# A change to a kernel

A Trainium2 kernel in raw Bass. Each change is traced through the code before it is run; then its result is given, and at the end why.

## The inputs

From the reference program:

~~~python
D_MODEL = 1024
BATCH = 1
SEQ = 512
DEPTH = 2
N_A_LAYERS = DEPTH // 2
N_B_LAYERS = DEPTH - N_A_LAYERS
HEAD_DIM = 64
RWKV_HEADS = D_MODEL // HEAD_DIM
DECAY_LORA = 64
AAA_LORA = 64
GATE_LORA = 160
ATTN_HEADS = D_MODEL // HEAD_DIM
KV_HEADS = 4
GROUP = ATTN_HEADS // KV_HEADS
WINDOW = 128
BLOCK = 128
D_FF = 2816
CONV_WIDTH = 3
RMS_EPS = 1e-6
GN_EPS = 64e-5
NEG_INF = -1e30
CHUNK = 64
Q_BLOCK = 128
N_BUCKETS = 32
MAX_DISTANCE = 128
A_HEADS = 4
A_HEAD_DIM = 64
A_V_DIM = 2 * A_HEAD_DIM
A_WIDTH = A_HEADS * A_V_DIM
B_HEADS = 8
B_HEAD_DIM = 64
B_WIDTH = B_HEADS * B_HEAD_DIM
IDX_HEADS = 8
IDX_DIM = 64
TOPK_MAX = 256
BIAS_HEADS = A_HEADS + B_HEADS
L0_WIDTH = A_WIDTH + B_WIDTH
L0_SIZES = (A_HEADS * 2 * A_HEAD_DIM, A_HEADS * 2 * A_HEAD_DIM, A_WIDTH,
            B_WIDTH, B_HEAD_DIM, B_HEAD_DIM,
            IDX_HEADS * IDX_DIM, IDX_DIM, IDX_HEADS,
            L0_WIDTH)
L0_COLS = sum(L0_SIZES)
C_HEADS = 16
C_NOPE = 64
C_ROPE = 32
C_V = 64
def setup_inputs(seed=0):
    out = dict(first_inputs(seed))
    for name, value in second_inputs(seed + 1).items():
        if name != "x":
            out[name + "_2"] = value
    return out
def setup_inputs(seed=0):
    import zlib
    import numpy as np
    out = dict(_drawn_inputs(seed))
    spreads = {}
    factors = {'w_decay1': 8.0,
     'w_decay2': 8.0,
     'sinks': 8.0,
     'conv_b': 3.357,
     'rel_bias_2': 3.871,
     'e_norm_2': 8.0,
     'e_lam_q1_2': 8.0,
     'e_lam_k1_2': 8.0,
     'e_lam_q2_2': 8.0,
     'e_lam_k2_2': 8.0,
     'e_subln_2': 8.0,
     'o_norm_2': 8.0,
     'o_q_norm_2': 8.0,
     'o_kv_norm_2': 8.0,
     'final_norm_2': 2.829}
    for name, (base, spread) in spreads.items():
        noise = np.random.default_rng([zlib.crc32(name.encode()), seed]).standard_normal(out[name].shape)
        drawn = base * np.exp(spread * noise) if base else spread * noise
        out[name] = __import__('jax').numpy.asarray(drawn.astype(out[name].dtype))
    for name, factor in factors.items():
        out[name] = (out[name] * factor).astype(out[name].dtype)
    return out
~~~

## The kernel

This version passes the check below. Parts that the changes do not touch are left out, as marked.

~~~python
from contextlib import ExitStack
import numpy as np
import concourse.bass as bass
from concourse import mybir
F32 = mybir.dt.float32
ALU = mybir.AluOpType
ACT = mybir.ActivationFunctionType
AX = mybir.AxisListType
P = 128
T = 512
D = 1024
KT = D // P
DFF = 2816
FT = DFF // P
HD = 64
CH = 64
NC = T // CH
PAIRS = D // (2 * HD)
# ... lines 19 to 41 left out
def consts_rwkv():
# ... lines 43 to 45 left out
    gram = np.concatenate([strict, upto], 1)
    eye = np.tile(np.eye(CH), (2, 1))
    parts = {
        "ident": np.eye(P), "ones": np.ones((P, P)), "head_ones": two_heads(np.ones((CH, CH))),
        "gram_mask": np.concatenate([gram, gram], 1),
        "first_t": np.tile(level_mask(1).T, (2, 1)),
        "levels": np.concatenate([np.tile(level_mask(2 ** k), (2, 1)) for k in range(6)], 1),
# ... lines 53 to 56 left out
def consts_attn():
# ... lines 58 to 65 left out
    trig[HD:HD + 32] = np.tile(np.cos(ang), (2, 1))
# ... lines 67 to 72 left out
    at, n = {}, 0
    for name, a in parts.items():
        at[name] = (n, a.shape[1])
        n += a.shape[1]
    return at, np.concatenate([np.asarray(a, np.float32) for a in parts.values()], 1)
CR_AT, CR = packed(consts_rwkv())
# ... lines 79 to 99 left out
        self.sem, self.names, self.next = sem, names, 0
        self.index = {n: i for i, n in enumerate(names)}
        assert len(self.index) == len(names)
    def at(self, turn, name):
        return turn * len(self.names) + (self.index[name] + 1)
    def done(self, instruction, name):
        assert self.names[self.next % len(self.names)] == name, (self.names[self.next % len(self.names)], name)
        self.next += 1
        instruction.then_inc(self.sem, 1)
class Kernel:
    def __init__(self, nc, ctx, ins, out):
        self.nc, self.ins, self.out, self.ctx = nc, ins, out, ctx
        self.arena = ctx.enter_context(nc.sbuf_tensor("arena", [P, ARENA], F32))
        self.ps = ctx.enter_context(nc.psum_tensor("banks", [P, 8, T], F32))
# ... lines 114 to 123 left out
    def at(self, off, *shape):
        n = int(np.prod(shape))
        assert off + n <= ARENA, (off, shape)
        v = self.arena[:, off:off + n]
        return v if len(shape) == 1 else v.rearrange(
            "p (a b) -> p a b", a=shape[0]) if len(shape) == 2 else v.rearrange(
            "p (a b c) -> p a b c", a=shape[0], b=shape[1])
# ... lines 131 to 136 left out
    def const(self, at, name):
        o, n = at[name]
        return self.arena[:, CONST0 + o:CONST0 + o + n]
# ... lines 140 to 153 left out
class Norm:
# ... lines 155 to 162 left out
    def tensor(self, pe, squares, ones, bank, tiles=KT):
        n = self.turn["pe"]
        self.turn["pe"] += 1
        for t in range(KT):
            by = self.dve if t % 2 else self.act
            pe.wait_ge(by.sem, by.at(n, f"square{t}"))
# ... lines 169 to 177 left out
    def scalar(self, act, source, squares, bank, root, eps, tiles=KT):
        n = self.turn["act"]
        self.turn["act"] += 1
        for t in range(0, KT, 2):
            if t:
                act.wait_ge(self.pe.sem, self.pe.at(n, f"sum{t - 2}"))
# ... lines 184 to 188 left out
        act.wait_ge(self.pe.sem, self.pe.at(n, f"sum{KT - 1}"))
        self.act.done(act.activation(root[:, 0:QB], self.k.ps[:, bank, 0:QB], ACT.Sqrt, bias=eps, scale=1.0 / (tiles * P)),
                      "root")
    def vector(self, dve, root, squares, outs, tiles=KT):
        n = self.turn["dve"]
        self.turn["dve"] += 1
        V = self.dve
        def own(name):
            dve.wait_ge(V.sem, V.at(n, name))
        source = outs[0][1]
        for t in range(1, KT, 2):
            if t > 1:
                dve.wait_ge(self.pe.sem, self.pe.at(n, f"sum{t - 2}"))
# ... lines 202 to 220 left out
        for out, source, g, spare in outs:
            for t in range(tiles):
# ... lines 223 to 228 left out
                if t >= 1:
                    dve.wait_ge(self.scaled, self.total - 1)
                    dve.tensor_tensor(out[:, t - 1, :], out[:, t - 1, :], spare[:, t - 1, :], ALU.add)
            if spare is not None:
                dve.wait_ge(self.scaled, self.total)
                dve.tensor_tensor(out[:, tiles - 1, :], out[:, tiles - 1, :], spare[:, tiles - 1, :], ALU.add)
# ... lines 235 to 237 left out
NAMES = ["TH", "TA", "BL", "SG", "CS", "K", "SQ", "INV", "KKN", "K2", "BN", "RK", "R", "V", "KC", "BC", "G0", "G1", "BON0", "BON1",
         "VT", "BT", "KTM", "TI", "Y", "YSQ"]
DEC0 = TILE0 + len(NAMES) * T
AR0 = DEC0 + NC * (CH + 1)
GA0 = AR0 + 2 * NC * P
XZ0 = GA0 + NC * 256
SM0 = XZ0 + 2 * T
# ... lines 245 to 261 stand in the diff
TAIL_ACT = ["y", "y_square", "y_root"]
TAIL_DVE = ["y_var", "y_inverse", "y_r0", "y_r1", "y_r2", "y_r3", "normed", "biased", "gated"]
class TimeMix:
    def __init__(self, k):
        self.k = k
        self.dense_pe = Steps(k.sem("mix_projected"), DENSE)
        self.side_pe = Steps(k.sem("mix_side_summed"), SIDE)
        self.turned_pe = Steps(k.sem("mix_turned"), TURNED)
        self.turned_act = Steps(k.sem("mix_turned_copied"), TURNED)
        self.early_act = Steps(k.sem("mix_early_act"), EARLY_ACT)
        self.early_dve = Steps(k.sem("mix_early_dve"), EARLY_DVE)
        self.level_pe = Steps(k.sem("mix_level_pe"), LEVEL_PE)
        self.level_dve = Steps(k.sem("mix_level_dve"), LEVEL_DVE)
        self.scan_pe = Steps(k.sem("mix_scan_pe"), SCAN_PE)
# ... lines 276 to 278 left out
        self.tail_act = Steps(k.sem("mix_tail_act"), TAIL_ACT)
        self.tail_dve = Steps(k.sem("mix_tail_dve"), TAIL_DVE)
# ... lines 281 to 284 left out
        at = k.at
        self.xr, self.xk, self.xv = at(X0, KT, T), at(XK0, KT, T), at(XV0, KT, T)
        self.xx = at(TILE0, KT, T)
        self.hw, self.hg0, self.hg1 = at(HW0, T), at(HW0 + T, T), at(HW0 + 2 * T, T)
        self.t = {n: at(TILE0 + i * T, T) for i, n in enumerate(NAMES)}
        self.dec = at(DEC0, NC, CH + 1)
        self.ar = [at(AR0 + i * NC * P, NC, P) for i in range(2)]
        self.ga = at(GA0, NC, 256)
        self.xz = at(XZ0, 2 * T).rearrange("p (g w c t) -> p g w c t", g=2, w=2, c=4)
        self.ti = self.t["TI"].rearrange("p (c t) -> p c t", c=NC)
        self.rhs, self.u, self.faded = (at(SM0 + i * CH, CH) for i in range(3))
        self.s = [at(SM0 + (3 + i) * CH, CH) for i in range(2)]
        small = SM0 + 5 * CH
        self.last = at(small, NC)
        self.key_root, self.key_var, self.y_root, self.y_var = (at(small + 8 + i * 8, 8) for i in range(4))
# ... lines 300 to 305 stand in the diff
    def hidden_tensor(self, pe):
        k, ps = self.k, self.k.ps
        pe.wait_ge(k.landed[0], 16)
        for n, x in enumerate((self.xr, self.xk)):
            pe.wait_ge(self.mixed, n + 1)
            for t in range(KT):
                ins = pe.matmul(ps[:, 0, :], k.ring[0][:, (n * KT + t) * P:(n * KT + t + 1) * P], x[:, t, :],
# ... lines 313 to 325 left out
        ps = self.k.ps
# ... lines 327 to 336 left out
    def mixes(self, dve):
# ... lines 338 to 345 left out
        for n, (i, out) in enumerate(zip((1, 4, 5, 0, 2, 3), outs + outs)):
            if n >= 3:
                dve.wait_ge(self.hid_pe, n - 2)
            for t in range(KT):
                dve.scalar_tensor_tensor(out[:, t, :], self.xx[:, t, :], k.vec("mu", t + i * KT), k.h[:, t, :], ALU.mult,
                                         ALU.add)
# ... lines 352 to 355 left out
    def dense_tensor(self, pe, n, first, end):
        k, ps, A = self.k, self.k.ps, self.early_act
        slot, D_ = n % 2, self.dense_pe
        ring = k.ring[slot]
        def w(b):
            return ring[:, b * P:b * P + P]
        def since(n, name):
            if n >= 0:
                pe.wait_ge(A.sem, A.at(n, name))
        for j in range(first, end):
            if j < 8:
# ... lines 367 to 372 stand in the diff
                if j == 7:
# ... lines 374 to 383 stand in the diff
                if t == 0:
                    since(n, "key_square")
                ins = pe.matmul(ps[:, 4, :], w(t), self.xr[:, t, :], start=t == 0, stop=t == 7)
                if t == 7:
                    D_.done(ins, "r")
            elif j < 25:
                t = j - 17
                if t == 0:
                    since(n, "w")
                ins = pe.matmul(ps[:, 5, :], w(16 + t), self.xv[:, t, :], start=t == 0, stop=t == 7)
                if t == 7:
                    D_.done(ins, "v")
            elif j == 25:
                since(n, "a")
                pe.matmul(ps[:, 6, :], w(25), self.hg0, start=True, stop=False)
            else:
                D_.done(pe.matmul(ps[:, 6, :], w(26)[0:32], self.hg1[0:32], start=False, stop=True), "g")
# ... lines 401 to 406 left out
    def token_spread(self, pe, bank, factors):
        for b in range(QB):
            for h, rows in enumerate(self.HEADS):
                ins = pe.matmul(self.k.ps[rows, bank, b * P:b * P + P],
                                factors[:, 2 * b + h:2 * b + h + 1].broadcast_to([P, HD]), self.ident, start=b == 0,
                                stop=b == QB - 1)
        return ins
    def key_sum_tensor(self, pe, n):
        pe.wait_ge(self.early_act.sem, self.early_act.at(n, "key_square"))
        self.side_pe.done(self.token_sums(pe, 3, self.t["SQ"]), "key_sum")
    def key_spread_tensor(self, pe, n):
        pe.wait_ge(self.early_dve.sem, self.early_dve.at(n, "key_r3"))
        self.side_pe.done(self.token_spread(pe, 3, self.key_root), "key_spread")
    def bonus_tensor(self, pe, n):
# ... lines 421 to 453 stand in the diff
            pe.wait_ge(self.scan_dve.sem, self.scan_dve.at(n - 1, f"u{NC - 1}"))
        for c in range(NC):
# ... lines 456 to 472 stand in the diff
        self.tail_pe.done(self.token_spread(pe, 6, self.y_root), "spread")
    def levels_tensor(self, pe, n, fill):
        ps, S, V = self.k.ps, self.level_pe, self.level_dve
# ... lines 476 to 507 stand in the diff
        pe.wait_ge(lv.sem, lv.at(n, f"XZ{LEVELS[-1]}_1"))
        S.done(inputs(0), "rhs0")
        for c in range(NC):
            cols = slice(c * CH, c * CH + CH)
# ... lines 512 to 539 stand in the diff
            fill(2 * c + 1)
    def tensor(self, pe):
        self.dense_tensor(pe, 0, 0, 13)
# ... lines 543 to 558 stand in the diff
                    if i == 1:
                        self.key_sum_tensor(pe, n + 1)
                    if i == 7:
                        self.key_spread_tensor(pe, n + 1)
            self.opening_tensor(pe, n)
            if more:
                self.dense_tensor(pe, n + 1, 0, 3)
            self.levels_tensor(pe, n, level_fill)
# ... lines 567 to 569 left out
    def early_scalar(self, act, n, names):
        k, ps, t = self.k, self.k.ps, self.t
        A, D_, V, S = self.early_act, self.dense_pe, self.early_dve, self.side_pe
# ... lines 573 to 575 left out
        for name in names:
# ... lines 577 to 590 left out
            elif name == "blend":
                act.wait_ge(A.sem, A.at(n, "a"))
# ... lines 593 to 605 left out
            elif name == "r":
                since(V, n - 1, "r_decayed")
                ins = act.activation(t["R"], ps[:, 4, :], ACT.Copy)
            elif name == "v":
                since(self.level_dve, n - 1, "bonus")
                since(self.turned_pe, n - 1, "V")
                ins = act.activation(t["V"], ps[:, 5, :], ACT.Copy)
            elif name == "g":
                since(self.tail_dve, n - 2, "gated")
                ins = act.activation(t[f"G{n % 2}"], ps[:, 6, :], ACT.Copy)
# ... lines 616 to 622 stand in the diff
        if n:
            act.wait_ge(V.sem, V.at(n - 1, "normed"))
        A.done(act.activation(self.t["Y"], self.k.ps[:, 7, :], ACT.Copy), "y")
        A.done(act.activation(self.t["YSQ"], self.k.ps[:, 7, :], ACT.Square), "y_square")
    def y_root_scalar(self, act, n):
        act.wait_ge(self.tail_pe.sem, self.tail_pe.at(n, "var"))
        self.tail_act.done(act.activation(self.y_root, self.k.ps[:, 6, 0:8], ACT.Sqrt, bias=self.k.eps_gn, scale=1.0 / HD),
                           "y_root")
    def faded_scalar(self, act, n, c):
        act.wait_ge(self.scan_dve.sem, self.scan_dve.at(n, f"state{c - 1}"))
        self.scan_act.done(act.activation(self.faded, self.s[c % 2], ACT.Copy, scale=self.last[:, c:c + 1]), f"faded{c}")
    def scalar(self, act):
        self.early_scalar(act, 0, EARLY_ACT)
        for n in range(PAIRS):
            more = n + 1 < PAIRS
# ... lines 638 to 655 left out
    def early_vector(self, dve, n, names):
        k, ps, t, A, V, S = self.k, self.k.ps, self.t, self.early_act, self.early_dve, self.side_pe
        by_chunk, ar = self.by_chunk, self.ar[n % 2]
        r, v = self.key_root, self.key_var
        def own(name):
            dve.wait_ge(V.sem, V.at(n, name))
        def ready(name):
            dve.wait_ge(A.sem, A.at(n, name))
# ... lines 664 to 666 left out
        for name in names:
# ... lines 668 to 699 left out
                ins = dve.tensor_tensor(t["KC"], t["K2"], t["INV"], ALU.mult)
# ... lines 701 to 708 left out
                ins = dve.scalar_tensor_tensor(t["BC"], t["BN"], 0.5, t["INV"], ALU.mult, ALU.mult)
            elif name == "a_decayed":
                since(self.scan_pe, n - 2, f"y{NC - 1}")
                ins = dve.scalar_tensor_tensor(ar[:, :, 0:CH], by_chunk(t["KKN"]), -1.0, self.dec[:, :, 0:CH], ALU.mult, ALU.mult)
            elif name == "rk":
                ready("r")
                since(S, n - 1, "bonus")
                ins = dve.scalar_tensor_tensor(t["RK"], t["R"], k.vec("r_k", n), t["K2"], ALU.mult, ALU.mult)
            elif name == "r_decayed":
                ins = dve.tensor_tensor(ar[:, :, CH:P], by_chunk(t["R"]), self.dec[:, :, 1:CH + 1], ALU.mult)
            V.done(ins, name)
    def opening_vector(self, dve, n):
        k, ps, S, V = self.k, self.k.ps, self.level_pe, self.level_dve
        x, z = self.xz[:, :, 0, :, :], self.xz[:, :, 1, :, :]
        every = [P, 2, 4, CH]
        def over(a):
            return a.unsqueeze(1).unsqueeze(1).broadcast_to(every)
        def in_halves(a):
# ... lines 727 to 751 stand in the diff
        for lv in LEVELS:
# ... lines 753 to 769 stand in the diff
        V.done(dve.tensor_copy(self.last, self.dec[:, :, CH:CH + 1].rearrange("p c t -> p (c t)")), "lasts")
        dve.wait_ge(V.sem, V.at(n, "lasts"))
        for c in range(NC):
            last = self.last[:, c:c + 1]
            dve.wait_ge(S.sem, S.at(n, f"rhs{c}"))
            V.done(dve.tensor_copy(self.rhs, ps[:, 0, 0:CH]), f"rhs{c}")
            fill(3 * c)
            dve.wait_ge(S.sem, S.at(n, f"u{c}"))
            V.done(dve.tensor_copy(self.u, ps[:, 1, 0:CH]), f"u{c}")
            fill(3 * c + 1)
            if c < NC - 1:
                dve.wait_ge(S.sem, S.at(n, f"state{c}"))
                if c:
                    dve.wait_ge(self.scan_act.sem, self.scan_act.at(n, f"faded{c}"))
                    ins = dve.scalar_tensor_tensor(self.s[(c + 1) % 2], ps[:, 2, 0:CH], last, self.faded, ALU.mult, ALU.add)
# ... lines 785 to 788 left out
    def tail_vector(self, dve, n, names):
        k, ps, t, V = self.k, self.k.ps, self.t, self.tail_dve
        r, v = self.y_root, self.y_var
        def own(name):
            dve.wait_ge(V.sem, V.at(n, name))
        for name in names:
            if name == "y_var":
                dve.wait_ge(self.tail_act.sem, self.tail_act.at(n, "y_root"))
# ... lines 797 to 821 left out
    def vector(self, dve):
# ... lines 823 to 827 left out
        for n in range(PAIRS):
            more = n + 1 < PAIRS
            def level_fill(lv):
                if n and lv in in_levels:
                    self.tail_vector(dve, n - 1, in_levels[lv])
                if more and lv == 5:
                    self.early_vector(dve, n + 1, ["sigmoid"])
# ... lines 835 to 872 left out
    def slab(self, pe, name, i, s, source, tiles=2, kt=KT, ready=None):
# ... lines 874 to 967 left out
    for n, (kind, _) in enumerate(BRIDGES):
# ... lines 969 to 991 left out
class Bridge:
# ... lines 993 to 1013 left out
    def sum_tensor(self, pe, n, which):
        bank = self.banks[n][0]
# ... lines 1016 to 1021 left out
    def spread_tensor(self, pe, n, which):
        bank = self.banks[n][1]
        r, _ = self.factors(which)
# ... lines 1025 to 1032 left out
    def root_scalar(self, act, n, which):
        r, _ = self.factors(which)
        act.wait_ge(self.pe.sem, self.pe.at(0, f"{n}.sum{which}"))
# ... lines 1036 to 1045 left out
    def scalar(self, act, n):
        k, lin, D_ = self.k, self.lin, self.dve
        kind, name = BRIDGES[n]
        base = BASE[name]
        if kind == "post":
            for m in range(KT):
                act.wait_ge(lin.summed, base + m + 1)
                act.activation(self.o[n][:, m, :], k.ps[:, m % 4, :], ACT.Copy)
                if m >= 3:
                    act.wait_ge(D_.sem, D_.at(0, f"{n}.a{m - 2}"))
                act.activation(self.sq[m % 2] if m else self.ss, k.ps[:, m % 4, :], ACT.Square).then_inc(lin.copied, 1)
            self.root_scalar(act, n, 1)
        for m in range(KT):
            if kind == "post":
                act.wait_ge(D_.sem, D_.at(0, f"{n}.x{m}"))
# ... lines 1061 to 1069 left out
    def own(self, dve, n, name):
        dve.wait_ge(self.dve.sem, self.dve.at(0, f"{n}.{name}"))
# ... lines 1072 to 1090 left out
    def vector(self, dve, n, loaded=None):
# ... lines 1092 to 1112 left out
        else:
            for m in range(KT):
                dve.wait_ge(lin.summed, base + m + 1)
                dve.tensor_tensor(k.x[:, m, :], k.x[:, m, :], k.ps[:, m % 4, :], ALU.add).then_inc(lin.copied, 1)
# ... lines 1117 to 1126 left out
class ConvUp:
# ... lines 1128 to 1134 left out
    def slab(self, pe, layer, i, s, source, ready=None, between=None):
# ... lines 1136 to 1188 left out
    def tap_vector(self, dve, layer, i, j, conv):
# ... lines 1190 to 1192 left out
        for tap, shift in ((1, 1), (0, 2)):
            dve.scalar_tensor_tensor(conv[j][:, shift:T], k.ps[:, UP + j, 0:T - shift], k.vec("conv", col + tap),
                                     conv[j][:, shift:T], ALU.mult, ALU.add).then_inc(self.taps, 1)
# ... lines 1196 to 1266 left out
class Attend:
    def __init__(self, k, name, parts):
        self.k = k
        self.couples = [(part, n, b) for part in parts for n in range(part.pairs) for b in range(QB)]
        self.count = len(self.couples)
        self.scored, self.turned, self.summed = (Steps(k.sem(f"{name}_{e}"), ["x"]) for e in ("scored", "turned", "summed"))
        self.exped, self.copied = (Steps(k.sem(f"{name}_{e}"), ["x"]) for e in ("exped", "copied"))
        self.masked, self.added, self.eased, self.scaled = (
            Steps(k.sem(f"{name}_{e}"), ["x"]) for e in ("masked", "added", "eased", "scaled"))
        self.group, self.final, self.ease, self.add = [], [], [], []
# ... lines 1277 to 1319 left out
    def turned_tensor(self, pe, c):
        for g, bank, heads in self.units(c):
            pe.wait_ge(self.scaled.sem, self.scaled.at(self.final[c] + (0 if self.couples[c][0].diff else heads[-1]), "x"))
            if c:
                pe.wait_ge(self.copied.sem, self.copied.at(max(x for x, y, _ in self.units(c - 1)), "x"))
            o = 0
            for w in heads:
                p = self.weights(c, w)
                for i in range(p.shape[1] // P):
                    ins = pe.transpose(self.k.ps[:, bank, o:o + P], p[:, i * P:i * P + P], self.ident)
                    o += P
            self.turned.done(ins, "x")
    def values_tensor(self, pe, c, free):
# ... lines 1333 to 1339 left out
        cols = slice(b * P, b * P + P)
# ... lines 1341 to 1352 left out
    def tensor(self, pe, ready, project, free, more=None):
# ... lines 1354 to 1364 left out
        for g, bank, heads in self.units(c):
# ... lines 1366 to 1390 left out
    def masks_vector(self, dve, c, sinks=None):
        part, n, b = self.couples[c]
        scale = -(96 ** -0.5) if part.latent else -1.0
        for w in range(2):
            raw = self.raw(c, w)
            wide = raw.shape[1]
            source = self.k.ps[:, w, 0:wide]
# ... lines 1398 to 1405 left out
            first, second = part.addend(n, w, b, wide)
            if second is not None:
                self.added.done(dve.tensor_tensor(raw, source, first, ALU.add), "x")
                dve.wait_ge(self.added.sem, self.added.at(self.add[c] + w, "x"))
                source, first = raw, second
# ... lines 1411 to 1427 left out
    def vector(self, dve, more, sinks=None, lam=None):
# ... lines 1429 to 1467 left out
class Window:
# ... lines 1469 to 1471 left out
        self.kd, self.vt = k.at(KD0, 4, T), k.at(VT0, QB, 256)
# ... lines 1473 to 1512 left out
    def kv_scalar(self, act, bridge):
        k = self.k
        r, _ = bridge.factors(2)
# ... lines 1516 to 1525 left out
    def tensor(self, pe, bridge):
        Q, A = self.queries, self.attend
# ... lines 1528 to 1534 left out
    def scalar(self, act):
        Q, A = self.queries, self.attend
        def more(s):
            Q.step_scalar(act, s, A)
            if s % 4 == 1 and s > 4:
                n = s // 4 - 1
                act.wait_ge(A.summed.sem, A.summed.at(4 * n + 3, "x"))
# ... lines 1542 to 1548 left out
class Second:
    def __init__(self, k, norm, lin, bridge):
# ... lines 1551 to 1566 left out
        self.lat_pe = Steps(k.sem("latent_norm_summed"), ["sum", "spread"])
# ... lines 1568 to 1581 left out
        self.norm_pe = Steps(k.sem("even_norm_summed"), [f"sum{n}" for n in range(4)] + [f"spread{n}" for n in range(4)])
# ... lines 1583 to 1586 left out
        self.qt, self.kt = [k.at(QT0 + i * T, T) for i in range(4)], [k.at(KT0 + i * T, T) for i in range(4)]
# ... lines 1588 to 1596 left out
    def even_in_tensor(self, pe):
        k, lin, name = self.k, self.lin, "e_in"
        lin.tensor_after(pe, name, self.bridge, 3, 1)
        ring, slot = lin.landed_tensor(pe, name, 2)
# ... lines 1601 to 1612 left out
        for j in range(6, 20):
            if j % 2 == 0:
                ring, slot = lin.landed_tensor(pe, name, j // 2)
            lin.tile_tensor(pe, name, j, ring, j % 2, slot,
                            fill=(lambda: self.logits_tensor(pe, self.between(j)[0])) if self.between(j) else None)
            for c in self.between(j)[1:]:
                self.logits_tensor(pe, c)
        for j in range(20, 28):
            s, b = (j - 20) // 4, j % 4
            if b == 0:
                ring, slot = lin.landed_tensor(pe, name, 10 + s)
# ... lines 1624 to 1632 left out
    def logits_tensor(self, pe, c):
# ... lines 1634 to 1652 left out
    def even_in_scalar(self, act):
        lin, name = self.lin, "e_in"
        act.wait_ge(lin.copied, 4 + BASE[name] + 4)
        for j in (4, 5):
            act.wait_ge(lin.summed, BASE[name] + j + 1)
            act.activation(self.vw[:, 2 * j - 8:2 * j - 6, :],
                           self.k.ps[:, j % 4, 0:144].rearrange("p (b n) -> p b n", b=2), ACT.Copy).then_inc(lin.copied, 1)
# ... lines 1660 to 1671 left out
        lin, bridge, name, V = self.lin, self.bridge, "e_in", self.index_dve
# ... lines 1673 to 1708 left out
    def bias_out(self, act):
        act.wait_ge(self.setup_act, 1)
        act.dma_start(bass.AP(self.scratch.ap().tensor, 0, [[P * 641, 12], [641, P], [1, 640]]),
                      self.line[0:12, :].unsqueeze(1).broadcast_to([12, P, 640])).then_inc(self.scratch_stored, 16)
# ... lines 1713 to 1752 left out
    def even_tensor(self, pe):
        k, Q, A = self.k, self.queries, self.even
# ... lines 1755 to 1760 left out
        def more(s):
# ... lines 1762 to 1782 left out
    def even_scalar(self, act):
        k, Q, A = self.k, self.queries, self.even
        def more(s):
            Q.step_scalar(act, s, A)
            n = s // 4 - 1
            if s % 4 == 1 and 0 <= n < 4:
                act.wait_ge(A.summed.sem, A.summed.at(4 * n + 3, "x"))
                self.norm_act.done(act.activation(self.oc[:, n, :], k.ps[:, 4, :], ACT.Copy), f"copy{n}")
                if n >= 2:
                    act.wait_ge(self.norm_pe.sem, self.norm_pe.at(0, f"sum{n - 2}"))
# ... lines 1793 to 1798 left out
    def even_vector(self, dve):
        k, A, V = self.k, self.even, self.norm_dve
        def own(name):
            dve.wait_ge(V.sem, V.at(0, name))
# ... lines 1803 to 1805 left out
        def more(s):
# ... lines 1807 to 1809 left out
            if s % 4 == 1 and pair >= 4:
                dve.wait_ge(A.summed.sem, A.summed.at(4 * pair + 3, "x"))
# ... lines 1812 to 1826 left out
        A.vector(dve, more, lam=self.lam)
    def odd_in_tensor(self, pe):
        k, lin, name = self.k, self.lin, "o_in"
        lin.tensor_after(pe, name, self.bridge, 4, 1)
        for j in range(4, 14):
            if j % 2 == 0:
                ring, slot = lin.landed_tensor(pe, name, j // 2)
# ... lines 1834 to 1839 left out
        ring, slot = lin.landed_tensor(pe, name, 7)
# ... lines 1841 to 1851 left out
        k, V = self.k, self.lat_dve
# ... lines 1853 to 1858 left out
    def latent_spread_tensor(self, pe):
        k, V = self.k, self.lat_dve
        r, _ = self.factors()
# ... lines 1862 to 1867 left out
    def odd_in_scalar(self, act):
# ... lines 1869 to 1872 left out
        for j in range(4, 14):
# ... lines 1874 to 1877 left out
            if j == 7:
                r, _ = self.factors()
                act.wait_ge(self.lat_pe.sem, self.lat_pe.at(0, "sum"))
# ... lines 1881 to 1886 left out
    def odd_in_vector(self, dve):
        k, lin, bridge, name, V = self.k, self.lin, self.bridge, "o_in", self.lat_dve
        def own(step):
            dve.wait_ge(V.sem, V.at(0, step))
# ... lines 1891 to 1922 left out
    def rope_vector(self, dve):
        k = self.k
        rows, other = slice(HD, HD + 32), slice(HD + 32, P)
        trig = k.const(CA_AT, "trig")
        dve.tensor_tensor(self.rot[0][rows], self.kg[other, 5, :], trig[other], ALU.mult).then_inc(self.rope_dve, 1)
        dve.tensor_tensor(self.rot[1][rows], self.kg[rows, 5, :], trig[rows], ALU.mult).then_inc(self.rope_dve, 1)
        dve.wait_ge(self.rope_dve, 2)
        for kt in self.kt:
            for part in (rows, other):
                dve.tensor_tensor(kt[part], self.rot[0][rows], self.rot[1][rows], ALU.add)
    def project_tensor(self, pe, n, what):
        k, S = self.k, self.odd_pe
# ... lines 1935 to 1956 left out
    def latent_tensor(self, pe):
        A = self.odd
# ... lines 1959 to 1976 left out
    def pair_scalar(self, act, n, what):
        k, S = self.k, self.odd_pe
        act.wait_ge(S.sem, S.at(n, what))
# ... lines 1980 to 1986 left out
    def latent_scalar(self, act):
        def more(s):
# ... lines 1989 to 1994 left out
    def pair_vector(self, dve, n, what):
        w = int(what[1])
        half = slice(HD, P)
# ... lines 1998 to 2001 left out
    def latent_vector(self, dve):
        A = self.odd
        def more(s):
# ... lines 2005 to 2008 left out
            if s % 4 == 1 and n >= 0:
                dve.wait_ge(A.summed.sem, A.summed.at(4 * n + 3, "x"))
# ... lines 2011 to 2050 left out
def program(nc, ins, out):
    with ExitStack() as ctx:
# ... lines 2053 to 2068 left out
        def _(sp):
# ... lines 2070 to 2086 left out
        def _(pe):
# ... lines 2088 to 2112 left out
        def _(act):
# ... lines 2114 to 2135 left out
        def _(dve):
# ... lines 2137 to 2167 left out
def blocks(w, cols=None):
# ... lines 2169 to 2178 left out
def laid_out(i):
# ... lines 2180 to 2225 left out
    half = np.concatenate([np.arange(16, 32), np.arange(16)])
# ... lines 2227 to 2250 left out
~~~

## The check

Each version is built for the chip and then run in the instruction-level simulator with its race detector on. The run must end, and the outputs must be finite and agree with the reference within bounds. A version can fail by a data race, a semaphore race, a deadlock, NaN or inf, wrong values, a read of memory that it has not written, or a refusal by the build. The simulator fills memory that was never written with NaN and refuses most reads of bytes that still belong to an earlier tile. The race detector takes semaphore waits and drains, with what follows from them, as order. Queue order serves between TensorE's matmuls and transposes, except in the row-tile case below; on another engine it does not order a compute instruction's write after an earlier compute instruction's read, whatever the distance. It also counts as data races, when nothing orders them, two engines on one PSUM bank and 32-partition quadrant, reads included; two matmuls from different row tiles of one tiling mode into one bank and quadrant; and two Pool instructions in which different Q7 cores both read or both write the same 16 partitions, the cores being counted from each operand's start partition. A wait on an engine's compute instruction covers its earlier compute instructions. Most reads of SBUF or PSUM bytes last written under another tensor's name are refused, padding included.

## Change 1, to the kernel above

~~~diff
--- before.py
+++ after.py
@@ -245,17 +245,16 @@
 RWKV_END = SM0 + 5 * CH + 64
 assert RWKV_END <= ARENA, RWKV_END
 LEVELS = range(1, 6)
-GRAMS = NC // 2
 DENSE = ["k", "w", "a", "r", "v", "g"]
 SIDE = ["key_sum", "key_spread", "bonus"]
 TURNED = ["V", "B", "K"]
 EARLY_ACT = ["k", "key_square", "w", "a", "blend", "decayed", "grown", "key_root", "r", "v", "g"]
 EARLY_DVE = ["sigmoid", "summed", "k2", "key_max", "key_inverse", "key_r0", "key_r1", "key_r2", "key_r3", "k_grown", "key_unit",
              "b", "b_grown", "a_decayed", "rk", "r_decayed"]
-LEVEL_PE = ["low"] + [f"gram{i}" for i in range(GRAMS)] + [f"{w}{lv}_{g}" for lv in LEVELS for w in ("T", "XZ") for g in range(2)]
-LEVEL_DVE = (["low", "x_first"] + [f"gram{i}" for i in range(GRAMS)] + ["z_one", "z_first", "bonus"]
+LEVEL_PE = ["low", "gram0", "gram1"] + [f"{w}{lv}_{g}" for lv in LEVELS for w in ("T", "XZ") for g in range(2)]
+LEVEL_DVE = (["bonus", "low", "x_first", "gram_b0", "gram_b1", "gram_k0", "z_one0", "z_one1", "z_first", "gram_k1"]
              + [f"{w}{lv}_{g}" for lv in LEVELS for w in ("T", "XZ") for g in range(2)])
-SCAN_PE = [f"{w}{c}" for c in range(NC) for w in (("rhs", "u", "state", "y") if c < NC - 1 else ("rhs", "u", "y"))]
+SCAN_PE = [f"{w}{c}" for c in range(NC) for w in (("rhs", "u", "side", "state", "y") if c < NC - 1 else ("rhs", "u", "side", "y"))]
 SCAN_ACT = [f"faded{c}" for c in range(1, NC - 1)]
 SCAN_DVE = ["lasts"] + [f"{w}{c}" for c in range(NC) for w in (("rhs", "u", "state") if c < NC - 1 else ("rhs", "u"))]
 TAIL_PE = ["var", "spread"]
@@ -300,6 +299,7 @@
         self.ident, self.ones = k.const(CR_AT, "ident"), k.const(CR_AT, "ones")
         self.eye, self.centre = k.const(CR_AT, "eye"), k.const(CR_AT, "centre")
     HEADS = [slice(0, HD), slice(HD, P)]
+    PLACES = [(HEADS[0], HEADS[1]), (HEADS[1], HEADS[0])]
     @staticmethod
     def by_chunk(a):
         return a.rearrange("p (c t) -> p c t", c=NC)
@@ -367,6 +367,8 @@
                 if j == 0:
                     pe.wait_ge(k.landed[slot], 16 * (n // 2 + 2))
                     since(n - 1, "r")
+                    if n:
+                        pe.wait_ge(self.level_dve.sem, self.level_dve.at(n - 1, "gram_k0"))
                 ins = pe.matmul(ps[:, 4, :], w(8 + j), self.xk[:, j, :], start=j == 0, stop=j == 7)
                 if j == 0:
                     k.begun(ins, slot)
@@ -374,10 +376,13 @@
                     D_.done(ins, "k")
             elif j == 8:
                 since(n - 1, "v")
-                D_.done(pe.matmul(ps[:, 5, :], w(24)[0:HD], self.hw[0:HD], start=True, stop=True), "w")
                 since(n - 1, "g")
+                if n:
+                    pe.wait_ge(self.level_dve.sem, self.level_dve.at(n - 1, "gram_k1"))
+                    pe.wait_ge(self.turned_act.sem, self.turned_act.at(n - 1, "B"))
                 if n >= 2:
                     pe.wait_ge(self.tail_dve.sem, self.tail_dve.at(n - 2, "normed"))
+                D_.done(pe.matmul(ps[:, 5, :], w(24)[0:HD], self.hw[0:HD], start=True, stop=True), "w")
                 D_.done(pe.matmul(ps[:, 6, :], w(24)[HD:P], self.hw[HD:P], start=True, stop=True), "a")
             elif j < 17:
                 t = j - 9
@@ -421,33 +426,21 @@
         pe.wait_ge(self.early_dve.sem, self.early_dve.at(n, "rk"))
         self.side_pe.done(pe.matmul(self.k.ps[:, 3, :], self.k.const(CR_AT, "head_ones"), self.t["RK"], start=True, stop=True),
                           "bonus")
-    def turned_tensor(self, pe, n, name):
-        if name == "V":
-            pe.wait_ge(self.early_act.sem, self.early_act.at(n, "v"))
-            if n:
-                pe.wait_ge(self.tail_act.sem, self.tail_act.at(n - 1, "y_square"))
-        else:
-            pe.wait_ge(self.turned_act.sem, self.turned_act.at(n, "V" if name == "B" else "B"))
-        source = self.t[{"V": "V", "B": "BC", "K": "KC"}[name]]
-        by = self.centre if name == "V" else self.eye
+    TURN_BANK = {"V": 7, "B": 6, "K": 3}
+    def turned_tensor(self, pe, n, names):
+        source = {"V": "V", "B": "BC", "K": "KC"}
         for c in range(NC):
-            for rows in self.HEADS:
-                ins = pe.matmul(self.k.ps[rows, 7, c * CH:c * CH + CH], source[rows, c * CH:c * CH + CH], by[rows], start=True,
-                                stop=True)
-        self.turned_pe.done(ins, name)
+            cols = slice(c * CH, c * CH + CH)
+            for name in names:
+                by = self.centre if name == "V" else self.eye
+                for rows, other in self.PLACES:
+                    ins = pe.matmul(self.k.ps[rows if name == "B" else other, self.TURN_BANK[name], cols],
+                                    self.t[source[name]][rows, cols], by[rows], start=True, stop=True)
+                if c == NC - 1:
+                    self.turned_pe.done(ins, name)
     def opening_tensor(self, pe, n):
-        ps, S, V, E = self.k.ps, self.level_pe, self.level_dve, self.early_dve
+        ps, S, V, E, A = self.k.ps, self.level_pe, self.level_dve, self.early_dve, self.early_act
         ar, bc, kc = self.ar[n % 2], self.by_chunk(self.t["BC"]), self.by_chunk(self.t["KC"])
-        def grams(i):
-            if i >= 2:
-                pe.wait_ge(V.sem, V.at(n, f"gram{i - 2}"))
-            for c in (2 * i, 2 * i + 1):
-                o = (c % 2) * 256
-                for rows in self.HEADS:
-                    pe.matmul(ps[rows, i % 2, o:o + P], bc[rows, c, :], ar[rows, c, :], start=True, stop=True)
-                for rows in self.HEADS:
-                    ins = pe.matmul(ps[rows, i % 2, o + P:o + 256], kc[rows, c, :], ar[rows, c, :], start=True, stop=True)
-            S.done(ins, f"gram{i}")
         self.bonus_tensor(pe, n)
         pe.wait_ge(E.sem, E.at(n, "r_decayed"))
         if n:
@@ -456,17 +449,25 @@
             for rows in self.HEADS:
                 ins = pe.matmul(ps[rows, 2, c * CH:c * CH + CH], ar[rows, c, 0:CH], bc[rows, c, :], start=True, stop=True)
         S.done(ins, "low")
-        self.turned_tensor(pe, n, "V")
-        grams(0)
-        grams(1)
-        self.turned_tensor(pe, n, "B")
-        grams(2)
-        grams(3)
-        self.turned_tensor(pe, n, "K")
+        pe.wait_ge(A.sem, A.at(n, "g"))
+        for i in range(2):
+            for c in range(4 * i, 4 * i + 4):
+                cols = slice(c % 4 * P, c % 4 * P + P)
+                for rows in self.HEADS:
+                    pe.matmul(ps[rows, i, cols], bc[rows, c, :], ar[rows, c, :], start=True, stop=True)
+                for rows, other in self.PLACES:
+                    ins = pe.matmul(ps[other, 4 + i, cols], kc[rows, c, :], ar[rows, c, :], start=True, stop=True)
+            S.done(ins, f"gram{i}")
+        if n:
+            pe.wait_ge(self.tail_act.sem, self.tail_act.at(n - 1, "y_square"))
+        self.turned_tensor(pe, n, ("V", "B"))
+        pe.wait_ge(V.sem, V.at(n, "bonus"))
+        self.turned_tensor(pe, n, ("K",))
     def var_tensor(self, pe, n):
         pe.wait_ge(self.tail_act.sem, self.tail_act.at(n, "y_square"))
         if n + 1 < PAIRS:
             pe.wait_ge(self.early_act.sem, self.early_act.at(n + 1, "g"))
+            pe.wait_ge(self.turned_act.sem, self.turned_act.at(n + 1, "B"))
         self.tail_pe.done(self.token_sums(pe, 6, self.t["YSQ"]), "var")
     def spread_tensor(self, pe, n):
         pe.wait_ge(self.tail_dve.sem, self.tail_dve.at(n, "y_r3"))
@@ -476,32 +477,34 @@
         xz, ti = self.xz, self.ti
         for lv in LEVELS:
             for g in range(2):
-                pe.wait_ge(V.sem, V.at(n, f"XZ{lv - 1}_{g}" if lv > 1 else f"gram{GRAMS - 1}"))
+                pe.wait_ge(V.sem, V.at(n, f"XZ{lv - 1}_{g}" if lv > 1 else f"gram_b{g}"))
                 for c in range(4):
-                    for rows in self.HEADS:
-                        ins = pe.matmul(ps[rows, g, c * CH:c * CH + CH], self.ga[rows, 4 * g + c, 0:CH], xz[rows, g, 0, c, :],
-                                        start=True, stop=True)
+                    for rows, other in self.PLACES:
+                        ins = pe.matmul(ps[other, g, 256 + c * CH:256 + c * CH + CH], self.ga[rows, 4 * g + c, 0:CH],
+                                        xz[rows, g, 0, c, :], start=True, stop=True)
                 S.done(ins, f"T{lv}_{g}")
-            fill(lv)
+            fill(lv, 0)
             for g in range(2):
                 pe.wait_ge(V.sem, V.at(n, f"T{lv}_{g}"))
+                if lv == 1 and g:
+                    pe.wait_ge(self.turned_act.sem, self.turned_act.at(n, "K"))
                 for c in range(4):
+                    cols = slice(c * CH, c * CH + CH)
                     if lv < LEVELS[-1]:
-                        for rows in self.HEADS:
-                            pe.matmul(ps[rows, 2 + g, c * CH:c * CH + CH], xz[rows, g, 1, c, :], ti[rows, 4 * g + c, :],
-                                      start=True, stop=True)
-                for c in range(4):
-                    for rows in self.HEADS:
-                        ins = pe.matmul(ps[rows, 2 + g, 256 + c * CH:256 + c * CH + CH], ti[rows, 4 * g + c, :],
-                                        xz[rows, g, 1, c, :], start=True, stop=True)
+                        for rows, other in self.PLACES:
+                            pe.matmul(ps[rows, g, cols], xz[other, g, 1, c, :], ti[other, 4 * g + c, :], start=True, stop=True)
+                    for rows, other in self.PLACES:
+                        ins = pe.matmul(ps[other, 2 + g, cols], ti[other, 4 * g + c, :], xz[other, g, 1, c, :], start=True,
+                                        stop=True)
                 S.done(ins, f"XZ{lv}_{g}")
+            fill(lv, 1)
     def scan_tensor(self, pe, n, fill):
         ps, S, V = self.k.ps, self.scan_pe, self.scan_dve
         ar, ga = self.ar[n % 2], self.ga
         vt, bt, kt = (self.by_chunk(self.t[x]) for x in ("VT", "BT", "KTM"))
         def inputs(c):
-            for rows in self.HEADS:
-                ins = pe.matmul(ps[rows, 0, 0:CH], ga[rows, c, P:P + CH], vt[rows, c, :], start=True, stop=c == 0)
+            for rows, other in self.PLACES:
+                ins = pe.matmul(ps[other, 0, 0:CH], ga[other, c, P:P + CH], vt[other, c, :], start=True, stop=c == 0)
             return ins
         pe.wait_ge(self.turned_act.sem, self.turned_act.at(n, "K"))
         lv = self.level_dve
@@ -512,28 +515,30 @@
             state, more = self.s[c % 2], c < NC - 1
             if c:
                 pe.wait_ge(V.sem, V.at(n, f"state{c - 1}"))
-                for rows in self.HEADS:
-                    ins = pe.matmul(ps[rows, 0, 0:CH], ar[rows, c, 0:CH], state[rows], start=False, stop=True)
+                for rows, other in self.PLACES:
+                    ins = pe.matmul(ps[other, 0, 0:CH], ar[rows, c, 0:CH], state[rows], start=False, stop=True)
                 S.done(ins, f"rhs{c}")
             fill(2 * c)
             pe.wait_ge(V.sem, V.at(n, f"rhs{c}"))
-            for rows in self.HEADS:
-                ins = pe.matmul(ps[rows, 1, 0:CH], self.xz[rows, c // 4, 1, c % 4, :], self.rhs[rows], start=True, stop=True)
+            for rows, other in self.PLACES:
+                ins = pe.matmul(ps[rows, 1, 0:CH], self.xz[other, c // 4, 1, c % 4, :], self.rhs[other], start=True, stop=True)
             S.done(ins, f"u{c}")
-            for rows in self.HEADS:
-                pe.matmul(ps[rows, 7, cols], vt[rows, c, :], ga[rows, c, P + CH:256], start=True, stop=False)
-            if c:
-                for rows in self.HEADS:
-                    pe.matmul(ps[rows, 7, cols], state[rows], ar[rows, c, CH:P], start=False, stop=False)
             if more:
                 inputs(c + 1)
-                for rows in self.HEADS:
-                    pe.matmul(ps[rows, 2, 0:CH], kt[rows, c, :], vt[rows, c, :], start=True, stop=False)
+                for rows, other in self.PLACES:
+                    pe.matmul(ps[rows, 2, 0:CH], kt[other, c, :], vt[other, c, :], start=True, stop=False)
+            for rows, other in self.PLACES:
+                ins = pe.matmul(ps[rows, 7, cols], vt[other, c, :], ga[other, c, P + CH:256], start=True, stop=False)
+            S.done(ins, f"side{c}")
             pe.wait_ge(V.sem, V.at(n, f"u{c}"))
+            pe.wait_ge(S.sem, S.at(n, f"side{c}"))
             if more:
                 for rows in self.HEADS:
                     ins = pe.matmul(ps[rows, 2, 0:CH], bt[rows, c, :], self.u[rows], start=False, stop=True)
                 S.done(ins, f"state{c}")
+            if c:
+                for rows in self.HEADS:
+                    pe.matmul(ps[rows, 7, cols], state[rows], ar[rows, c, CH:P], start=False, stop=False)
             for rows in self.HEADS:
                 ins = pe.matmul(ps[rows, 7, cols], self.u[rows], ga[rows, c, CH:P], start=False, stop=True)
             S.done(ins, f"y{c}")
@@ -543,16 +548,17 @@
         self.key_sum_tensor(pe, 0)
         self.dense_tensor(pe, 0, 13, 27)
         self.key_spread_tensor(pe, 0)
-        at_level = (0, 2, 4, 5, 6, 8)
+        in_level = {(1, 0): 1, (1, 1): 1, (2, 0): 1, (2, 1): 1, (3, 0): 1, (4, 1): 1, (5, 0): 2}
         for n in range(PAIRS):
             more = n + 1 < PAIRS
-            def level_fill(lv):
-                if lv == 1 and n:
+            def level_fill(lv, half):
+                if n and (lv, half) == (1, 0):
                     self.var_tensor(pe, n - 1)
-                if lv == 4 and n:
+                if n and (lv, half) == (3, 1):
                     self.spread_tensor(pe, n - 1)
-                if more:
-                    self.dense_tensor(pe, n + 1, 3 + at_level[lv - 1], 3 + at_level[lv])
+                if more and (lv, half) in in_level:
+                    first = 3 + sum(count for at, count in in_level.items() if at < (lv, half))
+                    self.dense_tensor(pe, n + 1, first, first + in_level[lv, half])
             def scan_fill(i):
                 if more:
                     self.dense_tensor(pe, n + 1, 11 + i, 12 + i)
@@ -616,7 +622,8 @@
             A.done(ins, name)
     def turned_scalar(self, act, n, name):
         act.wait_ge(self.turned_pe.sem, self.turned_pe.at(n, name))
-        self.turned_act.done(act.activation(self.t[{"V": "VT", "B": "BT", "K": "KTM"}[name]], self.k.ps[:, 7, :], ACT.Copy), name)
+        self.turned_act.done(act.activation(self.t[{"V": "VT", "B": "BT", "K": "KTM"}[name]], self.k.ps[:, self.TURN_BANK[name], :],
+                                            ACT.Copy), name)
     def y_scalar(self, act, n):
         A, V = self.tail_act, self.tail_dve
         act.wait_ge(self.scan_pe.sem, self.scan_pe.at(n, f"y{NC - 1}"))
@@ -727,25 +734,32 @@
             return a.rearrange("p (g c t) -> p g c t", g=2, c=4)
         def own(name):
             dve.wait_ge(V.sem, V.at(n, name))
+        def grams(i, first, bank):
+            mask = k.const(CR_AT, "gram_mask")[:, 0:P].unsqueeze(1).broadcast_to([P, 4, P])
+            return dve.tensor_tensor(self.ga[:, 4 * i:4 * i + 4, first:first + P],
+                                     ps[:, bank, :].rearrange("p (c t) -> p c t", c=4), mask, ALU.mult)
         eye = over(self.eye)
+        dve.wait_ge(self.side_pe.sem, self.side_pe.at(n, "bonus"))
+        if n >= 2:
+            dve.wait_ge(self.tail_dve.sem, self.tail_dve.at(n - 2, "biased"))
+        V.done(dve.tensor_tensor(self.t[f"BON{n % 2}"], ps[:, 3, :], self.t["V"], ALU.mult), "bonus")
         dve.wait_ge(S.sem, S.at(n, "low"))
         V.done(dve.tensor_tensor(x, in_halves(ps[:, 2, :]), over(k.const(CR_AT, "levels")[:, 0:CH]), ALU.mult), "low")
         own("low")
         V.done(dve.tensor_tensor(x, x, eye, ALU.add), "x_first")
-        mask = k.const(CR_AT, "gram_mask").unsqueeze(1).broadcast_to([P, 2, 256])
-        for i in range(GRAMS):
-            dve.wait_ge(S.sem, S.at(n, f"gram{i}"))
-            V.done(dve.tensor_tensor(self.ga[:, 2 * i:2 * i + 2, :], ps[:, i % 2, :].rearrange("p (c t) -> p c t", c=2), mask,
-                                     ALU.mult), f"gram{i}")
-        own(f"gram{GRAMS - 1}")
-        V.done(dve.tensor_tensor(z, self.ga.rearrange("p (g c) t -> p g c t", g=2)[:, :, :, 0:CH],
-                                 over(k.const(CR_AT, "first_t")), ALU.mult), "z_one")
-        own("z_one")
+        dve.wait_ge(S.sem, S.at(n, "gram0"))
+        V.done(grams(0, 0, 0), "gram_b0")
+        dve.wait_ge(S.sem, S.at(n, "gram1"))
+        V.done(grams(1, 0, 1), "gram_b1")
+        V.done(grams(0, P, 4), "gram_k0")
+        own("gram_b1")
+        for h, (rows, other) in enumerate(self.PLACES):
+            first_t = k.const(CR_AT, "first_t")[rows].unsqueeze(1).unsqueeze(1).broadcast_to([HD, 2, 4, CH])
+            V.done(dve.tensor_tensor(self.xz[other, :, 1, :, :], self.ga.rearrange("p (g c) t -> p g c t", g=2)[rows, :, :, 0:CH],
+                                     first_t, ALU.mult), f"z_one{h}")
+        own("z_one1")
         V.done(dve.tensor_tensor(z, z, eye, ALU.add), "z_first")
-        dve.wait_ge(self.side_pe.sem, self.side_pe.at(n, "bonus"))
-        if n >= 2:
-            dve.wait_ge(self.tail_dve.sem, self.tail_dve.at(n - 2, "biased"))
-        V.done(dve.tensor_tensor(self.t[f"BON{n % 2}"], ps[:, 3, :], self.t["V"], ALU.mult), "bonus")
+        V.done(grams(1, P, 5), "gram_k1")
     def levels_vector(self, dve, n, fill):
         k, ps, S, V = self.k, self.k.ps, self.level_pe, self.level_dve
         levels = k.const(CR_AT, "levels")
@@ -753,17 +767,17 @@
             mask = levels[:, lv * CH:lv * CH + CH].unsqueeze(1).broadcast_to([P, 4, CH])
             for g in range(2):
                 dve.wait_ge(S.sem, S.at(n, f"T{lv}_{g}"))
-                V.done(dve.tensor_tensor(self.ti[:, 4 * g:4 * g + 4, :], ps[:, g, 0:256].rearrange("p (c t) -> p c t", c=4), mask,
-                                         ALU.mult), f"T{lv}_{g}")
+                V.done(dve.tensor_tensor(self.ti[:, 4 * g:4 * g + 4, :], ps[:, g, 256:512].rearrange("p (c t) -> p c t", c=4),
+                                         mask, ALU.mult), f"T{lv}_{g}")
             fill(lv)
             for g in range(2):
                 dve.wait_ge(S.sem, S.at(n, f"XZ{lv}_{g}"))
                 if lv < LEVELS[-1]:
-                    both = self.xz[:, g].rearrange("p w c t -> p (w c t)")
-                    ins = dve.tensor_tensor(both, both, ps[:, 2 + g, :], ALU.add)
+                    both = self.xz[:, g].rearrange("p w c t -> p w (c t)")
+                    ins = dve.tensor_tensor(both, both, ps[:, g:g + 3:2, 0:256], ALU.add)
                 else:
                     z = self.xz[:, g, 1].rearrange("p c t -> p (c t)")
-                    ins = dve.tensor_tensor(z, z, ps[:, 2 + g, 256:512], ALU.add)
+                    ins = dve.tensor_tensor(z, z, ps[:, 2 + g, 0:256], ALU.add)
                 V.done(ins, f"XZ{lv}_{g}")
     def scan_vector(self, dve, n, fill):
         ps, S, V = self.k.ps, self.scan_pe, self.scan_dve
~~~

### Trace

1. Hunks in order.
 - Name lists: LEVEL_PE gets "gram0", "gram1"; LEVEL_DVE puts "bonus" first and splits grams into b/k halves; SCAN_PE gains "side{c}".
 - PLACES: pairs each 64-row half with the other half.
 - dense_tensor: new waits on gram_k0, gram_k1, turned "B" before banks 4, 5, 6 are reused; the "w" matmul moves after them.
 - turned_tensor: V to bank 7, B to bank 6, K to bank 3; its internal waits are removed.
 - opening_tensor: bonus, low, wait for "g", grams in banks 0, 1 (BC) and 4, 5 (KC), then V and B, then K.
 - var_tensor: extra wait on turned "B".
 - levels_tensor: T in columns 256:512 of bank g, X in 0:256 of bank g, Z in bank 2+g; fill in halves.
 - scan_tensor: cross-half operands, "side" step and wait.
 - tensor: in_level schedule; turned_scalar: TURN_BANK; opening_vector: bonus moved first, grams, z_one per half; levels_vector: new PSUM views.

2. Does each head's data stay consistent when halves swap? Head 0 (rows 0-63): BC gram lands in `ps[rows, i]`, KC gram in `ps[other, 4 + i]`, V and K in `other`, B in `rows`. Z is written by z_one to `xz[other]` from `ga[rows]`. T: `ga[rows]` with `xz[rows, g, 0]` goes to `other`, so ti sits with z. X is z[other] by ti[other] into `rows`; Z stays in `other`. In the scan, `ga[other]`, `vt[other]`, `rhs[other]`, `xz[other]` give u in `rows`, and `kt[other]` by `vt[other]` gives state in `rows`. Both operands of every matmul share partitions. The values agree.

3. DVE operands. `ps[:, g:g+3:2, 0:256]` selects banks 0, 2 for g=0 and 1, 3 for g=1, shape [128, 2, 256], matching `xz[:, g]` as p w (c t): X from bank g, Z from bank 2+g. Only one input is PSUM. z_one reads ga and first_t on the same rows, so the inputs share a start quadrant; only the output is shifted.

4. Do different row tiles meet in one bank and quadrant? Bank 0, scan: inputs(c+1) go other→other, then rhs goes rows→other. `pe.wait_ge(S.sem, S.at(n, f"side{c}"))` follows inputs(c+1) and the kt matmuls, so it covers both before rhs(c+1) and before bt in bank 2. Bank 7: side goes other→rows, y goes rows→rows; the side wait stands between. Is y0 ordered before side1? rhs1 is issued after y0; the DVE rhs1 waits for it and PE waits for the DVE rhs1 before side1, so yes. For c=7, rhs7 likewise covers y6. Steps order for c=0 is rhs, u, side, state, y, matching the list, and c=7 lacks state.

5. Level banks. T1_0 waits gram_b0, which waits gram0, before crossing row tiles in bank 0. XZ1_0 writes banks 0 and 2 after T1_0; DVE has finished bank 0 by then and low's read of bank 2 earlier. XZ1_1 writes bank 3 after `turned_act ... "K"`. T2_0 waits XZ1_0; T5 and XZ5 follow the same pattern. This holds.

6. Fill and bank 4-6 reuse. in_level counts 1+1+1+1+1+1+2 = 8, so pair n+1 runs 3..11 and scan_fill continues at 11. dense j=0 waits gram_k0(n), j=8 waits gram_k1(n) and B(n). gram_k1 needs only gram1 and z_one, none of which needs dense n+1, so no cycle appears there. Turned K waits the DVE bonus, which needs only PE's bonus and tail n-2: no cycle.

7. The moved bonus. `V.done(dve.tensor_tensor(self.t[f"BON{n % 2}"], ps[:, 3, :], self.t["V"], ALU.mult), "bonus")` reads t["V"], written on ScalarE by `act.activation(t["V"], ps[:, 5, :], ACT.Copy)`, the step "v". Which wait orders that write before the read? Formerly bonus stood after gram3 on DVE. Gram3 on PE came after `turned_tensor(pe, n, "V")`, whose line `pe.wait_ge(self.early_act.sem, self.early_act.at(n, "v"))` carried the order. Now bonus is first, and that wait is gone from turned_tensor; its replacement `pe.wait_ge(A.sem, A.at(n, "g"))` stands after bonus and low.

8. Following n=0. bonus waits only `side_pe.at(0, "bonus")`; the tail wait needs n >= 2. PE's bonus_tensor waits `early_dve.at(0, "rk")`. rk does `ready("r")`, and EARLY_ACT is ..., key_root, r, v, g: r is the ninth increment (value 9), v the tenth. A wait for 9 does not cover the later v. PE's own waits in dense 0..27 are on "key_square", "w" and "a" (values 2, 3, 4); key_sum waits key_square, key_spread waits key_r3. None reaches 10. r_decayed, in program order before bonus on DVE, has no wait on "v" either.

9. Could an unprinted line close it? early_vector lines for the steps before k_grown and the opening of `vector` are left out. Those steps produce sigmoid, key and decay quantities; the printed steps give no sign that one needs "v". For later n, v(n) is issued during or after the tail of scan n-1; faded6 is the last faded wait, and no printed DVE wait reaches v. The Trainium skill's overview says the engines run in parallel and synchronize only through semaphores, so PE's having finished the v matmul says nothing about the ScalarE copy.

10. Other moved reads. Bank 3 at bonus is written by PE and covered by the bonus wait; K overwrites it after `V.at(n, "bonus")`. `early_scalar` still waits level_dve "bonus" of n-1 before rewriting V, so the opposite direction is closed. Only the read-after-write on V is open.

11. Weighing. Bank layout, row tiles, step order and values hold. The first fault expected is in pair 0: VectorE's bonus reads t["V"] while ScalarE's "v" copy into it is unordered. The detector goes by semaphore order, so it should report this without an overlap in time; a refused read of unwritten V would be the secondary form. The forecast is a data race, with the remaining doubt in the left-out lines.

Verdict before the run: it fails with a data race (chance of passing: 10 in 100).

### Result

The version failed with a data race.

~~~text
RaceCondition: Single-core race (core 0)
READ(arena) without proper synchronization with prior op WRITE(arena) which is Activation instruction #19, but this READ is only synchronized with Activation instructions through #18.
Prior Instruction I-8806 : ACT Activation wait:S[mix_projected]>=5 out=[dt.float32@arena_set+34574:[[52992, 128], [1, 512]]] in=[dt.float32@banks_set+2560:[[4096, 128], [1, 512]], 0, 1, 0] func=ActivationFunctionType.Copy  update:S[mix_early_act]++1
Current Instruction I-11095 : DVE TensorTensor wait:S[mix_side_summed]>=3 out=[dt.float32@arena_set+37134:[[52992, 128], [1, 512]]] in=[dt.float32@banks_set+1536:[[4096, 128], [1, 512]], dt.float32@arena_set+34574:[[52992, 128], [1, 512]]] op=AluOpType.mult  update:S[mix_level_dve]++1
~~~

## Trying a fix

Steps 7 to 9 found it. I-11095 is VectorE's `bonus` product. Its arena input at 34574 is `t["V"]`, which Activation #19, I-8806, writes out of bank 5; the read is ordered only through #18. The repair needs the early_act "v" order ahead of `bonus`; the remaining V reader, `turned_tensor`, keeps it through "g".

~~~diff
--- before.py
+++ after.py
@@ -740,4 +740,5 @@
                                      ps[:, bank, :].rearrange("p (c t) -> p c t", c=4), mask, ALU.mult)
         eye = over(self.eye)
+        dve.wait_ge(self.early_act.sem, self.early_act.at(n, "v"))
         dve.wait_ge(self.side_pe.sem, self.side_pe.at(n, "bonus"))
         if n >= 2:
~~~

The new wait counts ScalarE's "v" of the same pair before VectorE reads `t["V"]`, in every pair. The printed waits of "v" name only pair n - 1 and its projection, so no cycle should arise, and no step count changes. The remaining risk is a second fault hidden by this early stop, in the moved banks, the row tiles or a left-out line; the printed orders appear closed, which favours a pass. Chance of passing: 85 in 100.

The patched version passed the check.

The pass confirms that the missing order was the only fault the check meets; the patched version was not run on a chip. The patch cures the fault: the product now waits for its operand's writer, in every pair. It keeps the change whole and gives up only VectorE's freedom to start `bonus` before ScalarE's "v". `ready("v")` at the "rk" step would order the product too, but it was not run and rests on left-out lines. PE finishes the next pair's "v" only in the scan fill of c = 6, after its wait for VectorE's `u6`, so a VectorE schedule that places "rk" before `u6` would deadlock. That `turned_tensor` is the remaining reader of `t["V"]` holds for the printed lines.

## Why change 1 failed

The deciding rule is the check's: the race detector takes semaphore waits and drains, with what follows from them, as order, so a read of what another engine wrote needs such an order, direct or through other engines, that reaches its operand's last writer.

In the original kernel the multiply followed the gram steps. PE issued those after `turned_tensor(pe, n, "V")`, which waited for "v".

A chip is exposed too: the Trainium skill's architecture page says engines synchronize only through semaphores and calls unsynced concurrent access a real hazard. Actual stale data there is not run.

The trace in hindsight. The forecast was right, and steps 7 and 8 decided it. Step 9 rested partly on left-out lines: the printed fills put PE's projection of a later pair's "v" late in the scan before it, but where ScalarE's copy stands against its `faded` steps is not printed, and the failing run stopped on pair 0, so it settles only that no hidden line ordered that first pair. The secondary form named in step 11 did not show in that run. The patched version keeps the swapped halves, the banks and the "side" waits as the change wrote them, so its pass bears out what steps 2, 4 and 5 conclude, as far as the check reaches.

To carry over. When a change moves a read earlier on one engine or drops a wait on another, trace which semaphore value still covers each operand's last writer; a wait that reaches the neighbouring step (here "r", 9) does not cover the next one ("v", 10).
